# A change to a kernel

A Trainium2 kernel in Tile for eight cores. Each change is traced through the code before it is run; then its result is given, and at the end why.

## The inputs

From the reference program:

~~~python
D_MODEL = 1024
BATCH = 1
SEQ = 256
DEPTH = 2
GRID_W = 64
CTX_LEN = 256
HEAD_DIM = 64
N_HEADS_A = 8
N_KV_A = 2
N_HEADS_B = 8
N_KV_B = 2
G_A = N_HEADS_A // N_KV_A
G_B = N_HEADS_B // N_KV_B
QA = N_HEADS_A * HEAD_DIM
KVA = N_KV_A * HEAD_DIM
QB = N_HEADS_B * HEAD_DIM
KVB = N_KV_B * HEAD_DIM
IN_PROJ_WIDTH = QA + 2 * KVA + QB + 2 * KVB
IN_SPLITS = (QA, QA + KVA, QA + 2 * KVA, QA + 2 * KVA + QB, QA + 2 * KVA + QB + KVB)
MIX_OUT_WIDTH = QA + QB
WINDOW = 128
Q_BLOCK = 128
ROPE_THETA = 10000.0
ATTN_SCALE = HEAD_DIM ** -0.5
CONV_WIDTH = 3
D_FF = 2816
N_EXPERTS = 8
TOP_K = 2
D_FF_EXPERT = 3584
N_ADA = 6
EPS = 1e-6
N_ATTN_LAYERS = (DEPTH + 1) // 2
N_CONV_LAYERS = DEPTH // 2
kernel_name = 'hybrid_dit_gqa_window_shortconv_moe'
_drawn_inputs = setup_float32
def setup_float32(seed: int = 0) -> dict:
    key = jax.random.key(0)
    ks = jax.random.split(key, 25)
    f32 = jnp.float32
    D = D_MODEL
    NE, NO = N_ATTN_LAYERS, N_CONV_LAYERS
    def nrm(k, shape, scale):
        return jax.random.normal(k, shape, f32) * scale
    return {
        'x': nrm(ks[0], (BATCH, SEQ, D), 1.0),
        'c': nrm(ks[1], (BATCH, D), 1.0),
        'ctx': nrm(ks[2], (BATCH, CTX_LEN, D), 1.0),
        'c_ctx': nrm(ks[3], (D,), 1.0),
        'ada_w': nrm(ks[4], (DEPTH, D, N_ADA * D), 0.5 * D ** -0.5),
        'ada_b': nrm(ks[5], (DEPTH, N_ADA * D), 0.01),
        'norm1_g': 1.0 + nrm(ks[6], (DEPTH, D), 0.05),
        'norm2_g': 1.0 + nrm(ks[7], (DEPTH, D), 0.05),
        'attn_w_in': nrm(ks[8], (NE, D, IN_PROJ_WIDTH), D ** -0.5),
        'attn_w_out': nrm(ks[9], (NE, MIX_OUT_WIDTH, D), MIX_OUT_WIDTH ** -0.5),
        'qnorm_a': 1.0 + nrm(ks[10], (NE, HEAD_DIM), 0.05),
        'knorm_a': 1.0 + nrm(ks[11], (NE, HEAD_DIM), 0.05),
        'qnorm_b': 1.0 + nrm(ks[12], (NE, HEAD_DIM), 0.05),
        'knorm_b': 1.0 + nrm(ks[13], (NE, HEAD_DIM), 0.05),
        'sink_b': nrm(ks[14], (NE, N_HEADS_B), 0.5),
        'ffn_w_gate': nrm(ks[15], (NE, D, D_FF), D ** -0.5),
        'ffn_w_up': nrm(ks[16], (NE, D, D_FF), D ** -0.5),
        'ffn_w_down': nrm(ks[17], (NE, D_FF, D), D_FF ** -0.5),
        'conv_w_in': nrm(ks[18], (NO, D, 3 * D), D ** -0.5),
        'conv_w': nrm(ks[19], (NO, CONV_WIDTH, D), CONV_WIDTH ** -0.5),
        'conv_w_out': nrm(ks[20], (NO, D, D), D ** -0.5),
        'router_w': nrm(ks[21], (NO, D, N_EXPERTS), D ** -0.5),
        'moe_w_gate': nrm(ks[22], (NO, N_EXPERTS, D, D_FF_EXPERT), D ** -0.5),
        'moe_w_up': nrm(ks[23], (NO, N_EXPERTS, D, D_FF_EXPERT), D ** -0.5),
        'moe_w_down': nrm(ks[24], (NO, N_EXPERTS, D_FF_EXPERT, D), D_FF_EXPERT ** -0.5),
    }
def setup_float32(seed=0):
    import zlib
    import numpy as np
    out = dict(_drawn_inputs(seed))
    spreads = {}
    factors = {'qnorm_a': 8.0, 'knorm_a': 8.0, 'qnorm_b': 8.0, 'knorm_b': 8.0, 'sink_b': 8.0}
    for name, (base, spread) in spreads.items():
        noise = np.random.default_rng([zlib.crc32(name.encode()), seed]).standard_normal(out[name].shape)
        drawn = base * np.exp(spread * noise) if base else spread * noise
        out[name] = jnp.asarray(drawn.astype(out[name].dtype))
    for name, factor in factors.items():
        out[name] = (out[name] * factor).astype(out[name].dtype)
    return out
def setup_inputs():
    return {k: jnp.asarray(v).astype(jnp.bfloat16) for k, v in setup_float32(0).items()}
~~~

## The kernel

This version passes the check below.

~~~python
import numpy as np
from concourse import mybir
import concourse.bass as bass
S8 = ("core_a", "core_b", "hbm")
BF = mybir.dt.bfloat16
F32 = mybir.dt.float32
I32 = mybir.dt.int32
ACTF = mybir.ActivationFunctionType
OP = mybir.AluOpType
AX = mybir.AxisListType
G8 = [list(range(8))]
EPS = 1e-6
NEG = -1.0e30
FT = [(0, 128), (128, 128), (256, 96)]
def input_shard_spec():
    return {
        "c": (None, S8),
        "c_ctx": (S8,),
        "ada_w": (None, S8, None),
        "attn_w_out": (None, None, S8),
        "ffn_w_gate": (None, None, S8),
        "ffn_w_up": (None, None, S8),
        "ffn_w_down": (None, S8, None),
        "conv_w": (None, None, S8),
        "conv_w_out": (None, None, S8),
        "router_w": (None, S8, None),
        "moe_w_gate": (None, S8, None, None),
        "moe_w_up": (None, S8, None, None),
        "moe_w_down": (None, S8, None, None),
    }
def rope_tables():
    half = 32
    inv = (10000.0 ** (-np.arange(0, half, 2, dtype=np.float32) / half)).astype(np.float32)
    tab = np.zeros((128, 2, 68), np.float32)
    for p in range(128):
        d = p % 64
        i = d // 2
        sgn = -1.0 if d % 2 == 0 else 1.0
        if i < 16:
            a = (np.arange(4, dtype=np.float32) * inv[i]).astype(np.float32)
            tab[p, 0, 0:4] = np.cos(a)
            tab[p, 1, 0:4] = sgn * np.sin(a)
        else:
            a = (np.arange(64, dtype=np.float32) * inv[i - 16]).astype(np.float32)
            tab[p, 0, 4:68] = np.cos(a)
            tab[p, 1, 4:68] = sgn * np.sin(a)
    return np.ascontiguousarray(tab.reshape(128, 136))
def const_bf():
    import ml_dtypes
    i = np.arange(128)
    ident = np.eye(128, dtype=np.float32)
    tri = (i[:, None] < i[None, :]).astype(np.float32)
    bd = (i[:, None] // 64 == i[None, :] // 64).astype(np.float32)
    return np.concatenate([ident, tri, bd], axis=1).astype(ml_dtypes.bfloat16)
def const_masks():
    import ml_dtypes
    i = np.arange(128)
    le = np.where(i[None, :] <= i[:, None], 0.0, NEG)
    ge = np.where(i[None, :] >= i[:, None], 0.0, NEG)
    b = np.concatenate([le, ge], axis=1)
    return np.concatenate([np.zeros_like(b), b], axis=0).astype(ml_dtypes.bfloat16)
def const_flags():
    f = np.zeros((2, 128, 4), np.float32)
    f[0, :, 0] = 1.0
    f[0, :, 2] = NEG
    f[1, :, 1] = 1.0
    return f.reshape(256, 4)
def kernel(tc, ins, outs):
    nc = tc.nc
    V, S, P, T, Y = nc.vector, nc.scalar, nc.gpsimd, nc.tensor, nc.sync
    out = outs[0]
    def gather(dst, src, pattern="R p f -> S p R f", kind="repeat"):
        with tc.collective(replica_groups=G8, shared_outs=[dst], sems=1) as cc:
            (recv,) = cc.sems
            inc = cc.remote_dma_broadcast_einops(dst, src, remote_sem=recv, **{kind: pattern})
            cc.wait_inc(recv, inc, acquire=[dst])
    def after(inst, gate):
        tc.add_manual_dep(inst.ins, gate.ins.name, mybir.DependencyInfo(mybir.DependencyClass.Sync, mybir.DependencyReason.DATA), reason="phase")
    def load(out, in_, gate=None, eng=Y):
        i = eng.dma_start(out=out, in_=in_)
        if gate is not None:
            after(i, gate)
        return i
    rope_d = nc.inline_tensor(rope_tables(), name="rope_tab")
    cbf_d = nc.inline_tensor(const_bf(), name="const_bf")
    msk_d = nc.inline_tensor(const_masks(), name="const_msk")
    flg_d = nc.inline_tensor(const_flags(), name="const_flg")
    with tc.sbuf_pool(name="big", bufs=1) as bigp, tc.sbuf_pool(name="sb", bufs=1) as pool, tc.psum_pool(name="ps", bufs=7) as pp, tc.psum_pool(name="pw", bufs=1) as pw, tc.manual_schedule(engines={mybir.EngineType.PE, mybir.EngineType.Activation, mybir.EngineType.DVE, mybir.EngineType.SP}):
        def big(shape, dt, name, kb):
            return bigp.tile(shape, dt, name=name, offset=int(kb * 1024))
        def rcv(shape=(128, 8, 256), dt=BF, name="rcv"):
            small = shape[2] < 64
            return pool.tile(list(shape), dt, name=name, tag="rcs" if small else "rcv", bufs=2)
        def snd():
            return pool.tile([128, 8, 256], BF, name="snd", tag="snd", bufs=2)
        def sb(shape, dt, name, **kw):
            return pool.tile(shape, dt, name=name, **kw)
        def bank(dt=F32):
            return pp.tile([128, 512 if dt == F32 else 1024], dt, name="bank", tag="bank")
        wgv = ins["moe_w_gate"][0, 0].rearrange("(k p) f -> p k f", p=128)
        wuv = ins["moe_w_up"][0, 0].rearrange("(k p) f -> p k f", p=128)
        wdv = ins["moe_w_down"][0, 0].rearrange("(f p) d -> p f d", p=128)
        SLOTS = [0, 1, 2, 3, 4, 13, 14, 15, 16, 17, 12, 11, 8, 9, 10, 5, 6, 7, 0, 1, 2]
        chunks = {}
        halves = [0]
        def stream(n, gate=None):
            for _ in range(n):
                g, sub = divmod(halves[0], 6)
                half, kind = divmod(sub, 3) if g < 6 else ((0, 0), (0, 1), (1, 0), (1, 1), (0, 2), (1, 2))[sub]
                i = 3 * g + kind
                halves[0] += 1
                if not half:
                    chunks[i] = big([128, 4, 1024] if kind == 2 else [128, 8, 512], BF, "wch%d" % i, 8 * SLOTS[i])
                w = chunks[i]
                if kind == 2:
                    step = 1 if halves[0] == 42 else 2
                    for f in range(2 * half, 2 * half + 2, step):
                        load(w[:, f:f + step], wdv[:, 4 * g + f:4 * g + f + step, :], gate)
                else:
                    o = g * 512 + half * 256
                    load(w[:, :, half * 256:half * 256 + 256], (wgv, wuv)[kind][:, :, o:o + 256], gate)
        c2 = sb([128, 2], BF, "c2")
        ada = [big([128, 6144], BF, "ada0", 64), big([128, 6144], BF, "ada1", 76)]
        cbf = sb([128, 384], BF, "cbf")
        xx = big([128, 4, 1024], BF, "xx", 88)
        vecs = sb([128, 128], BF, "vecs")
        win = big([128, 8, 320], BF, "win", 112)
        w3 = ins["attn_w_in"][0].rearrange("(k p) n -> p k n", p=128)
        pv = V.partition_id()
        load(c2[:, 0:1], ins["c"][0, :].rearrange("(p o) -> p o", o=1))
        load(c2[:, 1:2], ins["c_ctx"][:].rearrange("(p o) -> p o", o=1), eng=S)
        S.preload_act_table_set("natural_log_exp_and_others")
        load(ada[0][:, 0:2048], ins["ada_w"][0, :, 0:2048])
        for t in range(2):
            load(xx[:, 2 + t, :], ins["x"][0, t * 128:(t + 1) * 128, :])
        pid = Y.partition_id()
        isb = pid // 4
        kvo = (pid // 2) * 64 + isb * 640
        load(vecs[0:96, :], ins["ada_b"][:, :].rearrange("l (g p) -> (l g) p", p=128))
        load(vecs[96:112, :], ins["norm1_g"][:, :].rearrange("l (g p) -> (l g) p", p=128))
        load(vecs[112:128, :], ins["norm2_g"][:, :].rearrange("l (g p) -> (l g) p", p=128))
        ec = sb([128, 2], F32, "ec")
        S.activation(ec[:], c2[:], ACTF.Exp, scale=-1.0)
        load(cbf[:], cbf_d[:, :], eng=S)
        ident, tri, bdiag = [cbf[:, i * 128:(i + 1) * 128] for i in range(3)]
        zer = sb([128, 512], BF, "zer")
        P.memset(zer[:], 0.0)
        epsc = sb([128, 1], F32, "epsc")
        P.memset(epsc[:], EPS)
        ones = sb([128, 128], BF, "ones")
        P.memset(ones[:], 1.0)
        onesf = sb([128, 128], F32, "onesf")
        P.memset(onesf[:], 1.0)
        mhalf = sb([128, 2], F32, "mhalf")
        P.memset(mhalf[:], -0.5)
        iota1 = sb([128, 256], BF, "iota1")
        P.iota(iota1[:], pattern=[[1, 256]], base=1, channel_multiplier=0, allow_small_or_imprecise_dtypes=True)
        wb = pw.tile([128, 512], F32, name="wb")
        def warm(n):
            for _ in range(n):
                T.matmul(wb[:, 128:512], zer[:, 0:128], zer[:, 0:384], start=True, stop=True)
        V.tensor_scalar(ec[:], ec[:], 1.0, None, op0=OP.add)
        V.reciprocal(ec[:], ec[:])
        sc2 = sb([128, 2], BF, "sc2")
        V.tensor_tensor(sc2[:], c2[:], ec[:], op=OP.mult)
        sc2p = sb([128, 40], BF, "sc2p")
        P.memset(sc2p[:], 0.0)
        V.tensor_copy(sc2p[:, 0:1], sc2[:, 0:1])
        e1s = sb([128, 32], F32, "e1s")
        warm(6)
        for g in range(16):
            T.matmul(wb[:, 2 * g:2 * g + 2], ada[0][:, g * 128:(g + 1) * 128], sc2[:], start=True, stop=True)
        g1 = V.tensor_copy(e1s[:], wb[:, 0:32])
        e1r = rcv((128, 8, 32), F32, name="e1r")
        gather(e1r[:], e1s[:])
        identf = sb([128, 128], F32, "identf")
        tpv = bank(BF)
        warm(5)
        T.transpose(tpv[:, 0:128], vecs[:], ident)
        warm(7)
        load(win[:, :, 0:128], w3[:, :, bass.ds(pid * 128 + isb * 256, 128)], g1)
        load(xx[:, 0:2, :], ins["ctx"][0].rearrange("(t p) d -> p t d", p=128), g1)
        load(win[:, :, 128:192], w3[:, :, bass.ds(kvo + 512, 64)], g1)
        load(win[:, :, 256:320], w3[:, :, bass.ds(kvo + 640, 64)], g1)
        ropec = sb([128, 2, 68], F32, "ropec")
        load(ropec[:], rope_d[:, :].rearrange("p (t a) -> p t a", t=2), g1)
        nv = sb([4, 2, 64], BF, "nv")
        for i, n in enumerate(("qnorm_a", "qnorm_b", "knorm_a", "knorm_b")):
            load(nv[i:i + 1], ins[n][0:1, :].unsqueeze(1).to_broadcast([1, 2, 64]), g1)
        flg = sb([128, 4], F32, "flg")
        load(flg[:], flg_d[bass.ds(isb * 128, 128), :], g1)
        load(ada[0][:, 2048:4096], ins["ada_w"][0, :, 2048:4096], g1)
        load(ada[0][:, 4096:6144], ins["ada_w"][0, :, 4096:6144], g1)
        sink = sb([128, 2], BF, "sink")
        load(sink[:], ins["sink_b"][0:1, bass.ds((pid % 4) * 2, 2)].to_broadcast([128, 2]), g1)
        msk = sb([128, 2, 128], BF, "msk")
        load(msk[:], msk_d[bass.ds(isb * 128, 128), :].rearrange("p (a f) -> p a f", a=2), g1)
        wo = sb([128, 8, 128], BF, "wo")
        load(wo[:], ins["attn_w_out"][0].rearrange("(r p) n -> p r n", p=128), g1)
        cw3 = sb([3, 128], BF, "cw3")
        load(cw3[:], ins["conv_w"][0], g1)
        rw = sb([128, 8], BF, "rw")
        load(rw[:], ins["router_w"][0], g1)
        load(ada[1][:, 0:3072], ins["ada_w"][1, :, 0:3072], g1)
        load(ada[1][:, 3072:6144], ins["ada_w"][1, :, 3072:6144], g1)
        junk = big([128, 2, 1024], BF, "junk", 132)
        ssx = sb([128, 4], F32, "ssx")
        hT = big([128, 8, 512], BF, "hT", 104)
        rs = sb([128, 4], F32, "rs")
        dgx = big([128, 4, 128], BF, "dgx", 99)
        vT = sb([128, 128], F32, "vT")
        m0 = sb([128, 16, 2], F32, "m0")
        A0 = sb([128, 8, 2], F32, "A0")
        def stats(h):
            sl = slice(2 * h, 2 * h + 2)
            V.scalar_tensor_tensor(junk[:, 1], xx[:, 2 * h, :], 1.0, xx[:, 2 * h, :], op0=OP.mult, op1=OP.mult, accum_out=ssx[:, 2 * h:2 * h + 1])
            S.activation(junk[:, 0], xx[:, 2 * h + 1, :], ACTF.Square, accum_out=ssx[:, 2 * h + 1:2 * h + 2])
            S.activation(rs[:, sl], ssx[:, sl], ACTF.Ln, scale=1.0 / 1024, bias=epsc[:])
            S.activation(rs[:, sl], rs[:, sl], ACTF.Exp, scale=-0.5)
        def diags(h):
            for t in (2 * h, 2 * h + 1):
                V.tensor_scalar(dgx[:, t], ident, rs[:, t:t + 1], None, op0=OP.mult)
        def transp(h):
            tps = [bank() for _ in range(4)]
            for k in range(8):
                for t in range(2):
                    o = (k % 2) * 256 + t * 128
                    T.matmul(tps[k // 2][:, o:o + 128], xx[:, 2 * h + t, k * 128:(k + 1) * 128], dgx[:, 2 * h + t], start=True, stop=True)
            return tps
        def modulate(h, tps):
            j = 1 - h
            for k in range(8):
                src = tps[k // 2][:, (k % 2) * 256:(k % 2) * 256 + 256]
                dst = hT[:, k, 256 * h:256 * h + 256]
                if (k // 2) % 2:
                    S.activation(dst, src, ACTF.Identity, scale=A0[:, k, j:j + 1], bias=m0[:, k, j:j + 1])
                else:
                    V.tensor_scalar(dst, src, A0[:, k, j:j + 1], m0[:, k, j:j + 1], op0=OP.mult, op1=OP.add)
        stats(1)
        S.copy(identf[:], ident)
        V.tensor_copy(vT[:], tpv[:, 0:128])
        V.tensor_reduce(m0[:], e1r[:].rearrange("p r c -> p c r"), axis=AX.X, op=OP.add)
        V.tensor_tensor(m0[:], m0[:], vT[:, 0:16].unsqueeze(2).to_broadcast([128, 16, 2]), op=OP.add)
        diags(1)
        V.scalar_tensor_tensor(A0[:], m0[:, 8:16, :], 1.0, vT[:, 96:104].unsqueeze(2).to_broadcast([128, 8, 2]), op0=OP.add, op1=OP.mult)
        tps1 = transp(1)
        modulate(1, tps1)
        stats(0)
        nvs = sb([4, 128], BF, "nvs")
        nv2 = nv[:].rearrange("p h (i two) -> p (h i) two", two=2)
        nvs2 = nvs[:].rearrange("p (i two) -> p i two", two=2)
        for e in range(2):
            P.tensor_copy(nvs2[:, :, e], nv2[:, :, 1 - e])
        wsw = big([128, 8, 256], BF, "wsw", 140)
        w5 = win[:, :, 0:256].rearrange("p k (i two) -> p k i two", two=2)
        ws5 = wsw[:].rearrange("p k (i two) -> p k i two", two=2)
        for e in range(2):
            P.tensor_copy(ws5[:, :, 0:64, e], w5[:, :, 0:64, 1 - e])
        P.tensor_copy(win[:, :, 192:256], win[:, :, 128:192])
        for e in range(2):
            P.tensor_copy(ws5[:, :, 64:128, e], w5[:, :, 64:128, 1 - e])
        pa, pk, pc = bank(), bank(), bank()
        psq, psqw, pskw = pa[:, 0:256], pa[:, 256:512], pc[:, 0:256]
        psv = pc[:, 256:512]
        for k in range(8):
            T.matmul(psq, win[:, k, 0:128], hT[:, k, 256:512], start=(k == 0), stop=(k == 7))
        for k in range(8):
            T.matmul(psqw, wsw[:, k, 0:128], hT[:, k, 256:512], start=(k == 0), stop=(k == 7))
        sq = big([128, 3, 256], BF, "sq", 125)
        rn = big([128, 3, 256], F32, "rn", 126.5)
        tt = big([128, 4, 256], F32, "tt", 121)
        S.activation(sq[:, 0], psq, ACTF.Square)
        diags(0)
        cosT = big([128, 256], F32, "cosT", 117)
        sinT = big([128, 256], F32, "sinT", 118)
        for j, dst in enumerate((cosT, sinT)):
            P.tensor_tensor(dst[:].rearrange("p (r c) -> p r c", r=4), ropec[:, j, 0:4].unsqueeze(2).to_broadcast([128, 4, 64]),
                            ropec[:, j, 4:68].unsqueeze(1).to_broadcast([128, 4, 64]), op=OP.add)
        for k in range(8):
            T.matmul(pk[:, 256:512], win[:, k, 128:256], hT[:, k, 256:512], start=(k == 0), stop=(k == 7))
        tps0 = transp(0)
        for k in range(8):
            T.matmul(pskw, wsw[:, k, 128:256], hT[:, k, 256:512], start=(k == 0), stop=(k == 7))
        tpg = wb[:].bitcast(BF)
        T.transpose(tpg[:, 128:132], nv[:].rearrange("p h d -> p (h d)"), ident[0:4, 0:4])
        T.transpose(tpg[:, 132:136], nvs[:], ident[0:4, 0:4])
        for t in (2, 3):
            for k in range(8):
                T.matmul(psv[:, t * 64:t * 64 + 64], hT[:, k, t * 128:(t + 1) * 128], win[:, k, 256:320], start=(k == 0), stop=(k == 7))
        S.activation(sq[:, 1], pk[:, 256:512], ACTF.Square)
        modulate(0, tps0)
        gc = sb([128, 8], F32, "gc")
        V.tensor_copy(gc[:], tpg[:, 128:136])
        gsel = sb([128, 4], F32, "gsel")
        gc2 = gc[:].rearrange("p (x ab) -> p x ab", ab=2)
        V.tensor_scalar(gsel[:], gc2[:, :, 0], flg[:, 0:1], None, op0=OP.mult)
        V.scalar_tensor_tensor(gsel[:], gc2[:, :, 1], flg[:, 1:2], gsel[:], op0=OP.mult, op1=OP.add)
        pst = bank()
        T.matmul(pst[:, 0:256], bdiag, sq[:, 0], start=True, stop=True)
        T.matmul(pst[:, 256:512], bdiag, sq[:, 1], start=True, stop=True)
        V.scalar_tensor_tensor(tt[:, 0], psq, gsel[:, 0:1], cosT[:], op0=OP.mult, op1=OP.mult)
        V.scalar_tensor_tensor(tt[:, 1], psqw, gsel[:, 2:3], sinT[:], op0=OP.mult, op1=OP.mult)
        V.scalar_tensor_tensor(tt[:, 2], pk[:, 256:512], gsel[:, 1:2], cosT[:], op0=OP.mult, op1=OP.mult)
        V.scalar_tensor_tensor(tt[:, 3], pskw, gsel[:, 3:4], sinT[:], op0=OP.mult, op1=OP.mult)
        P.tensor_tensor(tt[:, 0], tt[:, 0], tt[:, 1], op=OP.add)
        V.tensor_tensor(tt[:, 2], tt[:, 2], tt[:, 3], op=OP.add)
        S.activation(rn[:, 0:2].rearrange("p a q -> p (a q)"), pst[:], ACTF.Ln, scale=1.0 / 64, bias=epsc[:])
        S.activation(rn[:, 0:2], rn[:, 0:2], ACTF.Exp, scale=-0.5)
        s8 = sb([128, 2], F32, "s8")
        V.tensor_scalar(s8[:], sink[:], flg[:, 1:2], flg[:, 2:3], op0=OP.mult, op1=OP.add)
        V.tensor_scalar(s8[:], s8[:], -1.0, None, op0=OP.mult)
        pkc = bank()
        for k in range(8):
            T.matmul(pkc[:, 0:256], win[:, k, 128:256], hT[:, k, 0:256], start=(k == 0), stop=(k == 7))
        S.activation(sq[:, 2], pkc[:, 0:256], ACTF.Square)
        for t in (0, 1):
            for k in range(8):
                T.matmul(psv[:, t * 64:t * 64 + 64], hT[:, k, t * 128:(t + 1) * 128], win[:, k, 256:320], start=(k == 0), stop=(k == 7))
        T.matmul(pst[:, 0:256], bdiag, sq[:, 2], start=True, stop=True)
        S.activation(rn[:, 2], pst[:, 0:256], ACTF.Ln, scale=1.0 / 64, bias=epsc[:])
        S.activation(rn[:, 2], rn[:, 2], ACTF.Exp, scale=-0.5)
        qT = big([128, 256], F32, "qT", 129.5)
        kT = big([128, 512], F32, "kT", 97)
        V.tensor_tensor(qT[:], tt[:, 0], rn[:, 0], op=OP.mult)
        V.tensor_tensor(kT[:, 256:512], tt[:, 2], rn[:, 1], op=OP.mult)
        V.scalar_tensor_tensor(kT[:, 0:256], pkc[:, 0:256], gsel[:, 1:2], rn[:, 2], op0=OP.mult, op1=OP.mult)
        vv = big([128, 4, 64], BF, "vv", 130.5)
        S.copy(vv[:].rearrange("p t d -> p (t d)"), psv)
        e1bs = sb([128, 32], F32, "e1bs")
        for g in range(16, 48):
            T.matmul(wb[:, g - 16:g + 24], ada[0][:, g * 128:(g + 1) * 128], sc2p[:], start=True, stop=True)
        gb = V.tensor_copy(e1bs[:], wb[:, 0:32])
        e1br = rcv((128, 8, 32), F32, name="e1br")
        gather(e1br[:], e1bs[:])
        wgu = big([128, 8, 704], BF, "wgu", 40)
        load(wgu[:, :, 0:352], ins["ffn_w_gate"][0].rearrange("(k p) n -> p k n", p=128), gb)
        load(wgu[:, :, 352:704], ins["ffn_w_up"][0].rearrange("(k p) n -> p k n", p=128), gb)
        mx = sb([128, 4], F32, "mx")
        pr = big([128, 4, 512], BF, "pr", 136)
        skb = big([128, 4, 64], F32, "skb", 131)
        rd = big([128, 256], F32, "rd", 132)
        pT = big([128, 4, 4, 128], BF, "pT", 100)
        sps = []
        for qt in range(2):
            two = [bank(), bank()]
            sps.extend(two)
            kt = 3 - qt
            for h in range(2):
                hp = slice(64 * h, 64 * h + 64)
                T.matmul(two[h][:], qT[hp, qt * 128:(qt + 1) * 128], kT[hp, :], start=True, stop=False)
            for h in range(2):
                T.matmul(two[h][:, kt * 128:(kt + 1) * 128], ident, msk[:, qt], start=False, stop=True)
        tpp = [bank(BF) for _ in range(3)]
        skd = sb([128, 4], F32, "skd")
        def u_max(u):
            c = slice(u, u + 1)
            g = V.reduce_max(mx[:, c], sps[u][:], axis=AX.X)
            V.scalar_tensor_tensor(mx[:, c], mx[:, c], -0.125, s8[:, u % 2:u % 2 + 1], op0=OP.mult, op1=OP.min)
            return g
        def u_exp(u):
            S.activation(pr[:, u], sps[u][:], ACTF.Exp, scale=0.125, bias=mx[:, u:u + 1])
        def q_sink(qt):
            sl = slice(2 * qt, 2 * qt + 2)
            S.activation(skd[:, sl], skd[:, sl], ACTF.Exp)
            P.tensor_copy(skb[:, sl], skd[:, sl].unsqueeze(2).to_broadcast([128, 2, 64]))
        def q_sub(qt):
            sl = slice(2 * qt, 2 * qt + 2)
            V.tensor_tensor(skd[:, sl], mx[:, sl], s8[:], op=OP.subtract)
        def u_tr(u):
            for kt in range(4):
                o = (u == 1) * 512 + kt * 128
                T.transpose(tpp[max(u - 1, 0)][:, o:o + 128], pr[:, u, kt * 128:(kt + 1) * 128], ident)
        def u_ev(u, copy, lo=0, hi=512):
            o = (u == 1) * 512
            copy(pT[:, u].rearrange("p k q -> p (k q)")[:, lo:hi], tpp[max(u - 1, 0)][:, o + lo:o + hi])
        def q_den0(qt):
            for h in range(2):
                T.matmul(pd[qt][64 * h:64 * h + 64, 0:128], skb[:, 2 * qt + h], identf[:], start=True, stop=False)
        def q_den(qt):
            for kt in range(4):
                for h in range(2):
                    T.matmul(pd[qt][64 * h:64 * h + 64, 0:128], ones[:, 0:64], pT[:, 2 * qt + h, kt, :], start=False, stop=(kt == 3))
        def q_pv(qt):
            for kt in range(4):
                for h in range(2):
                    T.matmul(po[64 * h:64 * h + 64, qt * 128:qt * 128 + 128], vv[:, kt, :], pT[:, 2 * qt + h, kt, :], start=(kt == 0), stop=(kt == 3))
        def q_rec(qt):
            qs = slice(qt * 128, qt * 128 + 128)
            S.activation(rd[:, qs], pd[qt][:, 0:128], ACTF.Ln)
            S.activation(rd[:, qs], rd[:, qs], ACTF.Exp, scale=-1.0)
        e1cs = sb([128, 48], F32, "e1cs")
        def e1c(lo, hi):
            for g in range(lo, hi):
                T.matmul(wb[:, g:g + 40], ada[1][:, g * 128:(g + 1) * 128], sc2p[:], start=True, stop=True)
        e1c(0, 24)
        stream(2, u_max(0))
        u_exp(0)
        u_max(1)
        u_tr(0)
        u_exp(1)
        e1c(24, 48)
        q_sub(0)
        u_max(2)
        u_tr(1)
        q_sink(0)
        u_exp(2)
        u_max(3)
        u_tr(2)
        u_exp(3)
        u_ev(0, V.tensor_copy)
        q_sub(1)
        u_ev(1, V.tensor_copy)
        po, pd = bank(), [bank(), bank()]
        q_den0(0)
        u_tr(3)
        q_sink(1)
        u_ev(2, V.tensor_copy)
        q_den(0)
        q_pv(0)
        u_ev(3, V.tensor_copy)
        q_rec(0)
        q_den0(1)
        q_den(1)
        q_pv(1)
        q_rec(1)
        S.preload_act_table_set("silu_and_others")
        e2s = pool.tile([128, 256], BF, name="e2s", tag="h1")
        mods = sb([128, 80], F32, "mods")
        m3 = mods[:].rearrange("p (j k) -> p j k", k=8)
        own = sb([128, 10], F32, "own")
        V.tensor_reduce(mods[:, 0:32], e1br[:].rearrange("p r c -> p c r"), axis=AX.X, op=OP.add)
        V.tensor_copy(e1cs[:], wb[:, 0:48])
        V.tensor_tensor(mods[:, 0:32], mods[:, 0:32], vT[:, 16:48], op=OP.add)
        xown = pool.tile([128, 2, 128], BF, name="xown", tag="h2")
        V.tensor_copy(xown[:], xx[:, 2:4, bass.ds(pv * 128, 128)])
        Bf = sb([128, 8, 32], BF, "Bf")
        P.memset(Bf[:], 0.0)
        V.tensor_copy(Bf[:, :, 0], m3[:, 1, :])
        for qt in range(2):
            qs = slice(qt * 128, qt * 128 + 128)
            ge2 = V.tensor_tensor(e2s[:, qs], po[:, qs], rd[:, qs], op=OP.mult)
        e2r = rcv(name="e2r")
        e1cr = rcv((128, 8, 48), F32, name="e1cr")
        with tc.collective(replica_groups=G8, shared_outs=[e2r[:], e1cr[:]], sems=2) as cc:
            inc = [cc.remote_dma_broadcast_einops(d, x, remote_sem=cc.sems[i], repeat="R p f -> S p R f") for i, (d, x) in enumerate(((e2r[:], e2s[:]), (e1cr[:], e1cs[:])))]
            cc.wait_inc(cc.sems[0], inc[0], acquire=[e2r[:]])
            cc.wait_inc(cc.sems[1], inc[1], acquire=[e1cr[:]])
        stream(1, ge2)
        V.tensor_copy(own[:, 0:4].unsqueeze(2), m3[:, 0:4, bass.ds(pv, 1)])
        vown = sb([128, 4], F32, "vown")
        V.tensor_copy(vown[:].unsqueeze(2), vT[:, 96:128].rearrange("p (j k) -> p j k", k=8)[:, :, bass.ds(pv, 1)])
        Afo = sb([128, 1], F32, "Afo")
        V.scalar_tensor_tensor(Afo[:], own[:, 2:3], 1.0, vown[:, 2:3], op0=OP.add, op1=OP.mult)
        xoT = sb([128, 256], BF, "xoT")
        warm(2)
        tp = bank(BF)
        for t in range(2):
            T.transpose(tp[:, t * 128:(t + 1) * 128], xown[:, t, :], ident)
        V.tensor_copy(xoT[:], tp[:, 0:256])
        T.transpose(tpg[:, 136:139], cw3[:], ident[0:3, 0:3])
        cw = sb([128, 3], F32, "cw")
        V.tensor_copy(cw[:], tpg[:, 136:139])
        dgw = sb([128, 3, 128], BF, "dgw")
        for j in range(3):
            V.tensor_scalar(dgw[:, j], ident, cw[:, j:j + 1], None, op0=OP.mult)
        bf6 = sb([128, 6], F32, "bf6")
        pbf = bank()
        for j in range(2):
            for i, (o, n) in enumerate(FT):
                for k in range(8):
                    T.matmul(pbf[0:n, 96 * j + 32 * i:96 * j + 32 * i + 32], wgu[:, k, 352 * j + o:352 * j + o + n], Bf[:, k, :], start=(k == 0), stop=(k == 7))
        for i, (o, n) in enumerate(FT):
            V.tensor_copy(bf6[0:n, i:6:3], pbf[0:n, 32 * i:192:96])
        warm(5)
        def residual(pm, gain, base, scale, name):
            xT = sb([128, 256], F32, "x" + name)
            V.scalar_tensor_tensor(xT[:], pm[:, 0:256], gain, base[:], op0=OP.mult, op1=OP.add)
            es = sb([128, 256], BF, "es" + name)
            ss = sb([128, 2], F32, "ss" + name)
            sqx = pool.tile([128, 256], BF, name="sqx", tag="sqx", bufs=2)
            g = V.tensor_scalar(es[:], xT[:], scale, None, op0=OP.mult)
            S.activation(sqx[:], xT[:], ACTF.Square)
            pl = bank()
            warm(4)
            for t in range(2):
                T.matmul(pl[:, t:t + 1], sqx[:, t * 128:(t + 1) * 128], ones[:, 0:1], start=True, stop=True)
            V.tensor_copy(ss[:], pl[:, 0:2])
            er = rcv(name="er" + name)
            sr = rcv((128, 8, 2), F32, name="sr" + name)
            with tc.collective(replica_groups=G8, shared_outs=[er[:], sr[:]], sems=2) as cc:
                inc = [cc.remote_dma_broadcast_einops(d[:], x[:], remote_sem=cc.sems[i], repeat="R p f -> S p R f") for i, (d, x) in enumerate(((er, es), (sr, ss)))]
                cc.wait_inc(cc.sems[0], inc[0], acquire=[er[:]])
                cc.wait_inc(cc.sems[1], inc[1], acquire=[sr[:]])
            warm(11)
            return xT, er, sr, g
        rgate = [None]
        def rstd_bcast(er):
            ms = pool.tile([128, 2], F32, name="ms", tag="ms", bufs=2)
            rgate[0] = V.tensor_reduce(ms[:], er[:].rearrange("p r c -> p c r"), axis=AX.X, op=OP.add)
            V.tensor_scalar(ms[:], ms[:], 1.0 / 1024, EPS, op0=OP.mult, op1=OP.add)
            P.tensor_tensor(ms[:], ms[:], mhalf[:], op=OP.pow)
            dg = pool.tile([128, 2, 128], F32, name="dg", tag="dg")
            V.tensor_tensor(dg[:], identf[:].unsqueeze(1).to_broadcast([128, 2, 128]), ms[:].unsqueeze(2).to_broadcast([128, 2, 128]), op=OP.mult)
            pb = bank()
            T.matmul(pb[:, 0:256], onesf[:], dg[:].rearrange("p t q -> p (t q)"), start=True, stop=True)
            r = pool.tile([128, 256], F32, name="rb", tag="rb")
            S.copy(r[:], pb[:, 0:256])
            return r
        pm = bank()
        for r in range(8):
            T.matmul(pm[:, 0:256], wo[:, r, :], e2r[:, r, :], start=(r == 0), stop=(r == 7))
        x1T, e3r, s3r, ge3 = residual(pm, own[:, 0:1], xoT, Afo[:], "1")
        wdn = big([128, 3, 1024], BF, "wdn", 51)
        load(wdn[:, 0:2, :], ins["ffn_w_down"][0, 0:256, :].rearrange("(k p) n -> p k n", p=128), ge3)
        load(wdn[0:96, 2, :], ins["ffn_w_down"][0, 256:352, :], ge3)
        wci = big([128, 8, 384], BF, "wci", 57)
        w4 = ins["conv_w_in"][0].rearrange("(k p) n -> p k n", p=128)
        for i in range(3):
            load(wci[:, :, i * 128:(i + 1) * 128], w4[:, :, bass.ds(pid * 128 + i * 1024, 128)], ge3)
        wco = sb([128, 8, 128], BF, "wco")
        load(wco[:], ins["conv_w_out"][0].rearrange("(k p) n -> p k n", p=128), ge3)
        V.tensor_reduce(mods[:, 32:80], e1cr[:].rearrange("p r c -> p c r"), axis=AX.X, op=OP.add)
        V.tensor_tensor(mods[:, 32:80], mods[:, 32:80], vT[:, 48:96], op=OP.add)
        V.tensor_copy(own[:, 4:10].unsqueeze(2), m3[:, 4:10, bass.ds(pv, 1)])
        Aco = sb([128, 2], F32, "Aco")
        V.scalar_tensor_tensor(Aco[:, 0:1], own[:, 5:6], 1.0, vown[:, 1:2], op0=OP.add, op1=OP.mult)
        V.scalar_tensor_tensor(Aco[:, 1:2], own[:, 8:9], 1.0, vown[:, 3:4], op0=OP.add, op1=OP.mult)
        Bc = sb([128, 8, 32], BF, "Bc")
        P.memset(Bc[:], 0.0)
        V.tensor_copy(Bc[:, :, 0], m3[:, 4, :])
        Am = sb([128, 8], F32, "Am")
        V.scalar_tensor_tensor(Am[:], m3[:, 8, :], 1.0, vT[:, 120:128], op0=OP.add, op1=OP.mult)
        rwf = sb([128, 8], F32, "rwf")
        V.tensor_copy(rwf[:], rw[:])
        rwA = sb([128, 8], F32, "rwA")
        V.tensor_scalar(rwA[:], rw[:], Aco[:, 1:2], None, op0=OP.mult)
        Bmo = sb([128, 128], F32, "Bmo")
        V.tensor_scalar(Bmo[:], onesf[:], own[:, 7:8], None, op0=OP.mult)
        e7s = sb([128, 154], F32, "e7s")
        h3 = lambda er, k: er[:, k, :]
        actT = sb([128, 3, 256], BF, "actT")
        fps = []
        for i, (o, n) in enumerate(FT):
            ps = bank()
            fps.append(ps)
            for j in range(2):
                for k in range(8):
                    T.matmul(ps[0:n, 256 * j:256 * j + 256], wgu[:, k, 352 * j + o:352 * j + o + n], h3(e3r, k), start=(k == 0), stop=(k == 7))
            if i == 0:
                r1 = rstd_bcast(s3r)
                stream(3, rgate[0])
        for i, (o, n) in enumerate(FT):
            gu = pool.tile([128, 2, 256], F32, name="gu", tag="gu", bufs=2)
            V.tensor_tensor(gu[0:n], fps[i][0:n, :].rearrange("p (j q) -> p j q", j=2), r1[0:n].unsqueeze(1).to_broadcast([n, 2, 256]), op=OP.mult)
            sg = pool.tile([128, 256], F32, name="sg", tag="sg", bufs=2)
            S.activation(sg[0:n], gu[0:n, 0], ACTF.Silu, bias=bf6[0:n, i:i + 1])
            V.scalar_tensor_tensor(actT[0:n, i], gu[0:n, 1], bf6[0:n, 3 + i:4 + i], sg[0:n], op0=OP.add, op1=OP.mult)
        e4s = snd()
        dps = [bank() for _ in range(4)]
        for i, (o, n) in ((0, FT[0]), (1, FT[1]), (2, FT[2])):
            for j in range(8):
                T.matmul(dps[j // 2][:, 256 * (j % 2):256 * (j % 2) + 256], wdn[0:n, i, j * 128:(j + 1) * 128], actT[0:n, i], start=(i == 0 and j % 2 == 0), stop=(i == 2 and j % 2 == 1))
        for jp in range(4):
            ge4 = (V.tensor_copy if jp % 2 else S.copy)(e4s[:, 2 * jp:2 * jp + 2].rearrange("p j q -> p (j q)"), dps[jp][:])
        e4r = rcv(name="e4r")
        gather(e4r[:], e4s[:], "R p S f -> S p R f", "rearrange")
        stream(1, ge4)
        warm(3)
        bc3 = sb([128, 3], F32, "bc3")
        pb = bank()
        for j in range(3):
            for k in range(8):
                T.matmul(pb[:, 32 * j:32 * j + 32], wci[:, k, 128 * j:128 * j + 128], Bc[:, k, :], start=(k == 0), stop=(k == 7))
        V.tensor_copy(bc3[:], pb[:, 0:96:32])
        T.matmul(wb[:, 48:56], Bmo[:], rwf[:], start=True, stop=True)
        V.tensor_copy(e7s[:, 146:154], wb[:, 48:56])
        warm(6)
        pm = bank()
        for r in range(8):
            mm = T.matmul(pm[:, 0:256], ident, e4r[:, r, :], start=(r == 0), stop=(r == 7))
            if r == 0:
                stream(1, mm)
        x2T, e5r, s5r, ge5 = residual(pm, own[:, 3:4], x1T, Aco[:, 0:1], "2")
        stream(1, ge5)
        cps = [bank(), bank(), bank()]
        for j in (1, 2, 0):
            for k in range(8):
                T.matmul(cps[j][:, 0:256], wci[:, k, 128 * j:128 * j + 128], h3(e5r, k), start=(k == 0), stop=(k == 7))
                if j == 2 and k == 4:
                    r2 = rstd_bcast(s5r)
                    stream(3, rgate[0])
        gu1 = pool.tile([128, 2, 256], F32, name="gu1", tag="gu", bufs=2)
        gu2 = pool.tile([128, 2, 256], F32, name="gu2", tag="gu", bufs=2)
        tcg, tu, tb = gu1[:, 0], gu1[:, 1], gu2[:, 0]
        z = pool.tile([128, 256], BF, name="z", tag="h2")
        V.tensor_tensor(tcg, cps[1][:, 0:256], r2[:], op=OP.mult)
        S.activation(tcg, tcg, ACTF.Identity, bias=bc3[:, 1:2])
        V.tensor_tensor(tu, cps[2][:, 0:256], r2[:], op=OP.mult)
        V.scalar_tensor_tensor(z[:], tu, bc3[:, 2:3], tcg, op0=OP.add, op1=OP.mult)
        V.tensor_tensor(tb, cps[0][:, 0:256], r2[:], op=OP.mult)
        warm(3)
        pz = bank()
        T.matmul(pz[:, 0:256], dgw[:, 1], z[:], start=True, stop=False)
        T.matmul(pz[:, 1:256], dgw[:, 0], z[:, 0:255], start=False, stop=False)
        T.matmul(pz[:, 0:255], dgw[:, 2], z[:, 1:256], start=False, stop=True)
        e6s = pool.tile([128, 256], BF, name="e6s", tag="h1")
        ge6 = V.scalar_tensor_tensor(e6s[:], tb, bc3[:, 0:1], pz[:, 0:256], op0=OP.add, op1=OP.mult)
        e6r = rcv(name="e6r")
        gather(e6r[:], e6s[:])
        stream(1, ge6)
        warm(11)
        pm = bank()
        for r in range(8):
            mm = T.matmul(pm[:, 0:256], wco[:, r, :], e6r[:, r, :], start=(r == 0), stop=(r == 7))
            if r == 0:
                stream(1, mm)
        x3T = pool.tile([128, 256], F32, name="x3T", tag="x1")
        V.scalar_tensor_tensor(x3T[:], pm[:, 0:256], own[:, 6:7], x2T[:], op0=OP.mult, op1=OP.add)
        x3b = sb([128, 256], BF, "x3b")
        V.tensor_copy(x3b[:], x3T[:])
        x3q = pool.tile([128, 256], BF, name="x3q", tag="sqx", bufs=2)
        S.activation(x3q[:], x3T[:], ACTF.Square)
        warm(3)
        tp = bank(BF)
        for t in range(2):
            T.transpose(tp[:, t * 128:(t + 1) * 128], x3b[:, t * 128:(t + 1) * 128], ident)
        S.copy(e7s[:, 0:128].bitcast(BF), tp[:, 0:256])
        pl = bank()
        for t in range(2):
            T.matmul(pl[:, 8 * t:8 * t + 8], x3T[:, t * 128:(t + 1) * 128], rwA[:], start=True, stop=True)
            T.matmul(pl[:, 16 + t:17 + t], x3q[:, t * 128:(t + 1) * 128], ones[:, 0:1], start=True, stop=True)
        V.tensor_copy(e7s[:, 128:144], pl[:, 0:16])
        ge7 = V.tensor_scalar(e7s[:, 144:146], pl[:, 16:18], 1.0 / 1024, EPS / 8, op0=OP.mult, op1=OP.add)
        e7r = rcv((128, 8, 154), F32, name="e7r")
        gather(e7r[:], e7s[:])
        stream(36 - halves[0], ge7)
        warm(11)
        dgg = pool.tile([128, 2, 128], F32, name="dgg", tag="dg")
        V.tensor_scalar(dgg[:, 0], identf[:], own[:, 9:10], None, op0=OP.mult)
        pg = bank()
        T.matmul(pg[:, 0:128], onesf[:], dgg[:, 0], start=True, stop=True)
        warm(5)
        g2r = sb([128, 128], F32, "g2r")
        V.tensor_copy(g2r[:], pg[:, 0:128])
        L = sb([128, 26], F32, "L")
        r3 = sb([128, 2], F32, "r3")
        V.tensor_reduce(r3[:], e7r[:, :, 144:146].rearrange("p r c -> p c r"), axis=AX.X, op=OP.add)
        P.tensor_tensor(r3[:], r3[:], mhalf[:, 0:2], op=OP.pow)
        V.tensor_reduce(L[:], e7r[:, :, 128:154].rearrange("p r c -> p c r"), axis=AX.X, op=OP.add)
        lg = sb([128, 2, 8], F32, "lg")
        top = sb([128, 2, 8], F32, "top")
        for t in range(2):
            V.scalar_tensor_tensor(lg[:, t], L[:, 8 * t:8 * t + 8], r3[:, t:t + 1], L[:, 18:26], op0=OP.mult, op1=OP.add)
        le = sb([128, 2], F32, "le")
        V.tensor_copy(le[:].unsqueeze(2), lg[:, :, bass.ds(pv, 1)])
        for t in range(2):
            V.max(top[:, t], lg[:, t])
        sel = sb([128, 2], BF, "sel")
        V.tensor_tensor(sel[:], le[:], top[:, :, 1], op=OP.is_ge)
        gt = sb([128, 2], F32, "gt")
        V.tensor_tensor(gt[:], top[:, :, 0], top[:, :, 1], op=OP.add)
        V.scalar_tensor_tensor(gt[:], gt[:], -0.5, le[:], op0=OP.mult, op1=OP.add)
        S.activation(gt[:], gt[:], ACTF.Tanh)
        pyx = [bank() for _ in range(3)]
        gath = [bank() for _ in range(4)]
        for b in gath[0:3]:
            T.matmul(b[:], zer[0:1, 0:128], zer[0:1, :], start=True, stop=True)
        for b in pyx[1:]:
            T.matmul(b[:], zer[0:1, 0:128], zer[0:1, :], start=True, stop=False)
        pos = gath[3][:, 0:3]
        T.matmul(pos[:, 0:1], tri, sel[:, 0:1], start=True, stop=True)
        T.matmul(pos[:, 1:2], tri, sel[:, 1:2], start=True, stop=False)
        T.matmul(pos[:, 1:2], ones[:], sel[:, 0:1], start=False, stop=True)
        T.matmul(pos[:, 2:3], ones[:], sel[:, 0:1], start=True, stop=False)
        T.matmul(pos[:, 2:3], ones[:], sel[:, 1:2], start=False, stop=True)
        warm(4)
        ps1 = sb([128, 2], F32, "ps1")
        cnt = sb([128, 3], I32, "cnt")
        cntf = sb([128, 2], F32, "cntf")
        V.scalar_tensor_tensor(ps1[:], pos[:, 0:2], 1.0, sel[:], op0=OP.add, op1=OP.mult)
        V.tensor_scalar(cnt[:, 0:1], pos[:, 2:3], 1.0, None, op0=OP.max)
        NS = 256
        Pr = sb([128, 2, NS], BF, "Pr")
        Pg = sb([128, 2, NS], BF, "Pg")
        for t in range(2):
            V.tensor_scalar(Pr[:, t], iota1[:, 0:NS], ps1[:, t:t + 1], r3[:, t:t + 1], op0=OP.is_equal, op1=OP.mult)
        def count_reg(eng, col, idx, top):
            v = nc.values_load(cnt[0:1, col:col + 1], engines=(eng.engine,), min_val=1, max_val=top, skip_runtime_bounds_check_because="made by max or add from a count of 256 tokens")
            reg = eng.shape_register(idx)
            eng.move_shape([reg], [[(1, v)]])
            return reg
        sreg, areg, vreg0 = count_reg(T, 0, 0, 256), count_reg(S, 0, 0, 256), count_reg(V, 0, 0, 256)
        hg = pool.tile([128, 8, 256], BF, name="hg", tag="hg")
        for kp in range(4):
            ps = gath[kp]
            for kk in range(2):
                k = 2 * kp + kk
                for t in range(2):
                    T.matmul(ps[:, kk * 256:kk * 256 + NS].shape_from_register(sreg), e7r[:, k, t * 64:(t + 1) * 64].bitcast(BF), Pr[:, t].shape_from_register(sreg), start=(t == 0), stop=(t == 1))
            for kk in range(2):
                k = 2 * kp + kk
                if kp % 2:
                    V.tensor_scalar(hg[:, k].shape_from_register(vreg0), ps[:, kk * 256:kk * 256 + NS].shape_from_register(vreg0), Am[:, k:k + 1], m3[:, 7, k:k + 1], op0=OP.mult, op1=OP.add)
                else:
                    S.activation(hg[:, k].shape_from_register(areg), ps[:, kk * 256:kk * 256 + NS].shape_from_register(areg), ACTF.Identity, scale=Am[:, k:k + 1], bias=m3[:, 7, k:k + 1])
        warm(2)
        V.tensor_scalar(cntf[:, 0:1], cnt[:, 0:1], 128.5, 511.0, op0=OP.is_ge, op1=OP.mult)
        V.tensor_scalar(cnt[:, 1:2], cntf[:, 0:1], 1.0, None, op0=OP.add)
        V.tensor_scalar(cntf[:, 1:2], cnt[:, 0:1], -12.0, 900.0, op0=OP.mult, op1=OP.add)
        V.tensor_scalar(cnt[:, 2:3], cntf[:, 1:2], 1.0, 384.0, op0=OP.max, op1=OP.min)
        V.tensor_scalar(gt[:], gt[:], 0.5, 0.5, op0=OP.mult, op1=OP.add)
        for t in range(2):
            V.tensor_scalar(Pg[:, t], iota1[:, 0:NS], ps1[:, t:t + 1], gt[:, t:t + 1], op0=OP.is_equal, op1=OP.mult)
        gub = gath[0:3]
        py = [gath[3]] + pyx
        wreg = None
        ysb = pool.tile([128, 2, 1024], BF, name="ysb", tag="snd", bufs=2)
        P.memset(ysb[:, 1, :], 0.0)
        ats = {}
        def gate_up(n):
            g, f = divmod(n, 4)
            wg, wu = chunks[3 * g], chunks[3 * g + 1]
            ps = gub[n % 3]
            for j, w in enumerate((wg, wu)):
                for k in range(8):
                    T.matmul(ps[:, 256 * j:256 * j + 256].shape_from_register(sreg), w[:, k, f * 128:(f + 1) * 128], hg[:, k, 0:256].shape_from_register(sreg), start=(k == 0), stop=(k == 7))
            sg = pool.tile([128, NS], F32, name="sgm", tag="sg", bufs=2)
            S.activation(sg[:], ps[:, 0:NS], ACTF.Silu)
            at = pool.tile([128, NS], BF, name="atm", tag="atm", bufs=4)
            V.tensor_tensor(at[:], ps[:, 256:256 + NS], sg[:], op=OP.mult)
            ats[n] = at
        def down(n, hhs=(0, 1)):
            g, f = divmod(n, 4)
            wd, at = chunks[3 * g + 2], ats[n]
            for hh in hhs:
                T.matmul(py[hh][:], at[:, 0:128], wd[:, f, hh * 512:(hh + 1) * 512], start=(n == 0), stop=(n == 27))
                T.matmul(py[2 + hh][:].shape_from_register(wreg), at[:, 128:256], wd[:, f, hh * 512:(hh + 1) * 512].shape_from_register(wreg), start=False, stop=(n == 27))
        for n in range(28):
            if n >= 20:
                for _ in range(2):
                    T.matmul(wb[:, 128:512].shape_from_register(freg), zer[:, 0:128], zer[:, 0:384].shape_from_register(freg), start=True, stop=True)
            gate_up(n)
            if n == 1:
                wreg = count_reg(T, 1, 1, 512)
                freg = count_reg(T, 2, 2, 384)
                PgT = pool.tile([128, 2, 256], BF, name="PgT", tag="rb")
                tp = wb[:].bitcast(BF)
                for s in range(2):
                    for t in range(2):
                        T.transpose(tp[:, s * 256 + t * 128:s * 256 + t * 128 + 128], Pg[:, t, s * 128:(s + 1) * 128], ident)
                V.tensor_copy(PgT[:].rearrange("p s q -> p (s q)"), tp[:, 0:512])
            if n == 2:
                vreg = count_reg(V, 1, 0, 512)
            if 2 <= n < 26:
                down(n - 2)
            if n == 5:
                stream(6)
        for n in (24, 25, 26):
            down(n)
        e8a = pool.tile([128, 2, 8, 128], BF, name="e8a", tag="snd", bufs=2)
        e9a = pool.tile([128, 2, 8, 128], BF, name="e9a", tag="hg")
        e8r = pool.tile([128, 2, 8, 128], BF, name="e8r", tag="rcv", bufs=2)
        x4 = pool.tile([128, 2, 128], F32, name="x4", tag="dg")
        e9s = sb([128, 2, 128], BF, "e9s")
        for hh in range(2):
            down(27, (hh,))
        for hh in range(2):
            cs = slice(hh * 512, hh * 512 + 512)
            (V.tensor_copy if hh else S.copy)(ysb[:, 0, cs], py[hh][:])
            V.tensor_copy(ysb[:, 1, cs].shape_from_register(vreg), py[2 + hh][:].shape_from_register(vreg))
        for hh in range(2):
            cs = slice(hh * 512, hh * 512 + 512)
            for t in range(2):
                ps = bank()
                T.matmul(ps[:], PgT[:, 0, t * 128:(t + 1) * 128], ysb[:, 0, cs], start=True, stop=False)
                T.matmul(ps[:].shape_from_register(wreg), PgT[:, 1, t * 128:(t + 1) * 128], ysb[:, 1, cs].shape_from_register(wreg), start=False, stop=True)
                (V.tensor_copy if t else S.copy)(e8a[:, t, 4 * hh:4 * hh + 4, :], ps[:].rearrange("p (j d) -> p j d", j=4))
        with tc.collective(replica_groups=G8, shared_outs=[e8r[:, 0], e8r[:, 1]], sems=2) as cc:
            inc = [cc.remote_dma_broadcast_einops(e8r[:, t], e8a[:, t], remote_sem=cc.sems[t], rearrange="R p S f -> S p R f") for t in range(2)]
            for t in range(2):
                cc.wait_inc(cc.sems[t], inc[t], acquire=[e8r[:, t]])
        warm(11)
        for t in range(2):
            pm = bank()
            for r in range(8):
                T.matmul(pm[:, 0:128], ident, e8r[:, t, r, :], start=(r == 0), stop=(r == 7))
            V.tensor_tensor(x4[:, t], pm[:, 0:128], g2r[:], op=OP.mult)
            V.tensor_tensor(e9s[:, t], x4[:, t], e7s[:, t * 64:t * 64 + 64].bitcast(BF), op=OP.add)
        with tc.collective(replica_groups=G8, shared_outs=[e9a[:, 0], e9a[:, 1]], sems=2) as cc:
            inc = [cc.remote_dma_broadcast_einops(e9a[:, t], e9s[:, t], remote_sem=cc.sems[t], repeat="R p d -> S p R d") for t in range(2)]
            for t in range(2):
                cc.wait_inc(cc.sems[t], inc[t], acquire=[e9a[:, t]])
        for t in range(2):
            Y.dma_start(out=out[0, t * 128:(t + 1) * 128, :], in_=e9a[:, t].rearrange("p r d -> p (r d)"))
~~~

## The check

Each version is built for the chip and then run in the instruction-level simulator with its race detector on. The run must end, and the outputs must be finite and agree with the reference within bounds. A version can fail by a data race, a semaphore race, a deadlock, NaN or inf, wrong values, a read of memory that it has not written, or a refusal by the build. The simulator fills memory that was never written with NaN and refuses most reads of bytes that still belong to an earlier tile. Tile gives a tile its slot at its first write; tiles of one tag take their slots in the order in which the code first writes them, while other ready work may be reordered; a deadlock over slots is found when the kernel is built.

## Change 1, to the kernel above

~~~diff
--- before.py
+++ after.py
@@ -51,20 +51,20 @@
     ident = np.eye(128, dtype=np.float32)
     tri = (i[:, None] < i[None, :]).astype(np.float32)
     bd = (i[:, None] // 64 == i[None, :] // 64).astype(np.float32)
-    return np.concatenate([ident, tri, bd], axis=1).astype(ml_dtypes.bfloat16)
+    c = np.concatenate([ident, tri, bd], axis=1).astype(ml_dtypes.bfloat16)
+    return np.concatenate([c, rope_tables().view(ml_dtypes.bfloat16)], axis=1)
 def const_masks():
     import ml_dtypes
     i = np.arange(128)
     le = np.where(i[None, :] <= i[:, None], 0.0, NEG)
     ge = np.where(i[None, :] >= i[:, None], 0.0, NEG)
     b = np.concatenate([le, ge], axis=1)
-    return np.concatenate([np.zeros_like(b), b], axis=0).astype(ml_dtypes.bfloat16)
-def const_flags():
+    m = np.concatenate([np.zeros_like(b), b], axis=0).astype(ml_dtypes.bfloat16)
     f = np.zeros((2, 128, 4), np.float32)
     f[0, :, 0] = 1.0
     f[0, :, 2] = NEG
     f[1, :, 1] = 1.0
-    return f.reshape(256, 4)
+    return np.concatenate([m, f.reshape(256, 4).view(ml_dtypes.bfloat16)], axis=1)
 def kernel(tc, ins, outs):
     nc = tc.nc
     V, S, P, T, Y = nc.vector, nc.scalar, nc.gpsimd, nc.tensor, nc.sync
@@ -81,10 +81,8 @@
         if gate is not None:
             after(i, gate)
         return i
-    rope_d = nc.inline_tensor(rope_tables(), name="rope_tab")
     cbf_d = nc.inline_tensor(const_bf(), name="const_bf")
     msk_d = nc.inline_tensor(const_masks(), name="const_msk")
-    flg_d = nc.inline_tensor(const_flags(), name="const_flg")
     with tc.sbuf_pool(name="big", bufs=1) as bigp, tc.sbuf_pool(name="sb", bufs=1) as pool, tc.psum_pool(name="ps", bufs=7) as pp, tc.psum_pool(name="pw", bufs=1) as pw, tc.manual_schedule(engines={mybir.EngineType.PE, mybir.EngineType.Activation, mybir.EngineType.DVE, mybir.EngineType.SP}):
         def big(shape, dt, name, kb):
             return bigp.tile(shape, dt, name=name, offset=int(kb * 1024))
@@ -121,7 +119,7 @@
                     load(w[:, :, half * 256:half * 256 + 256], (wgv, wuv)[kind][:, :, o:o + 256], gate)
         c2 = sb([128, 2], BF, "c2")
         ada = [big([128, 6144], BF, "ada0", 64), big([128, 6144], BF, "ada1", 76)]
-        cbf = sb([128, 384], BF, "cbf")
+        cbf = sb([128, 656], BF, "cbf")
         xx = big([128, 4, 1024], BF, "xx", 88)
         vecs = sb([128, 128], BF, "vecs")
         win = big([128, 8, 320], BF, "win", 112)
@@ -143,6 +141,7 @@
         S.activation(ec[:], c2[:], ACTF.Exp, scale=-1.0)
         load(cbf[:], cbf_d[:, :], eng=S)
         ident, tri, bdiag = [cbf[:, i * 128:(i + 1) * 128] for i in range(3)]
+        ropec = cbf[:, 384:656].bitcast(F32).rearrange("p (t a) -> p t a", t=2)
         zer = sb([128, 512], BF, "zer")
         P.memset(zer[:], 0.0)
         epsc = sb([128, 1], F32, "epsc")
@@ -182,19 +181,17 @@
         load(xx[:, 0:2, :], ins["ctx"][0].rearrange("(t p) d -> p t d", p=128), g1)
         load(win[:, :, 128:192], w3[:, :, bass.ds(kvo + 512, 64)], g1)
         load(win[:, :, 256:320], w3[:, :, bass.ds(kvo + 640, 64)], g1)
-        ropec = sb([128, 2, 68], F32, "ropec")
-        load(ropec[:], rope_d[:, :].rearrange("p (t a) -> p t a", t=2), g1)
+        load(ada[0][:, 2048:4096], ins["ada_w"][0, :, 2048:4096], g1)
         nv = sb([4, 2, 64], BF, "nv")
         for i, n in enumerate(("qnorm_a", "qnorm_b", "knorm_a", "knorm_b")):
             load(nv[i:i + 1], ins[n][0:1, :].unsqueeze(1).to_broadcast([1, 2, 64]), g1)
-        flg = sb([128, 4], F32, "flg")
-        load(flg[:], flg_d[bass.ds(isb * 128, 128), :], g1)
-        load(ada[0][:, 2048:4096], ins["ada_w"][0, :, 2048:4096], g1)
         load(ada[0][:, 4096:6144], ins["ada_w"][0, :, 4096:6144], g1)
+        mskf = sb([128, 264], BF, "mskf")
+        load(mskf[:], msk_d[bass.ds(isb * 128, 128), :], g1)
+        msk = mskf[:, 0:256].rearrange("p (a f) -> p a f", a=2)
+        flg = mskf[:, 256:264].bitcast(F32)
         sink = sb([128, 2], BF, "sink")
         load(sink[:], ins["sink_b"][0:1, bass.ds((pid % 4) * 2, 2)].to_broadcast([128, 2]), g1)
-        msk = sb([128, 2, 128], BF, "msk")
-        load(msk[:], msk_d[bass.ds(isb * 128, 128), :].rearrange("p (a f) -> p a f", a=2), g1)
         wo = sb([128, 8, 128], BF, "wo")
         load(wo[:], ins["attn_w_out"][0].rearrange("(r p) n -> p r n", p=128), g1)
         cw3 = sb([3, 128], BF, "cw3")
~~~

### Trace

1. Hunks in the diff's order.
   - `const_bf` appends `rope_tables()` viewed as bf16 columns.
   - `const_masks` absorbs the flags, and `const_flags` goes.
   - The inline tensors `rope_d` and `flg_d` go.
   - `cbf` grows from [128, 384] to [128, 656] BF.
   - `ropec` becomes an F32 view of `cbf[:, 384:656]`.
   - The `ropec` tile and its load go. The load of `ada[0][:, 2048:4096]` moves ahead of the `nv` loads.
   - The `flg` and `msk` tiles become views of a new `mskf` [128, 264] BF. Its load sits after the last `ada[0]` load and before `sink`.
   - No PSUM bank, pool tag, collective or semaphore line is edited.

2. Host shapes of the first table. `rope_tables` returns a contiguous (128, 136) float32 array: 2 x 68 values a row. The view as a 2-byte type gives (128, 272). The constants are three 128-wide blocks, (128, 384). The concatenation is (128, 656), which equals the new `cbf` tile and `cbf_d[:, :]`. `rope_tables` stands above `const_bf`, and `ml_dtypes` is imported inside the function.

3. Host shapes of the second table. `b` is (128, 256), and `m` is (256, 256). `f.reshape(256, 4).view(...)` is (256, 8). The result is (256, 264). Rows 0 to 127 hold the zero masks with f[0], that is (1, 0, NEG, 0). Rows 128 to 255 hold `b` with f[1], that is (0, 1, 0, 0). The old loads both took `bass.ds(isb * 128, 128)`, and so does the new one, so cores 0-3 and 4-7 receive the same pairs as before.

4. Do the views name the right bytes? `cbf[:, 384:656]` starts at byte 768 of the row and is 544 bytes long, or 136 floats. The F32 row pitch is 656 / 2 = 328 and the start 192, both whole. `rearrange("p (t a) -> p t a", t=2)` gives [128, 2, 68], matching `ropec[:, j, 0:4]` and `ropec[:, j, 4:68]`. `mskf[:, 256:264]` starts at byte 512, is 4 floats long, and its row of 264 makes 132 floats. Columns 0, 1 and 2 are read as `flg[:, 0:1]`, `[:, 1:2]` and `[:, 2:3]`. The Trainium skill on SBUF asks an operand to start at a multiple of its element size; 768 and 512 are multiples of 4, on tile bases padded to 32 bytes.

5. Are the operands legal? `ropec` is read by `P.tensor_tensor` from SBUF with broadcasts in later dimensions, as before. `flg` serves as a [128, 1] F32 scalar on DVE beside inputs starting at partition 0, so no second start quadrant appears. `s8` takes two pointer scalars, both F32. `msk[:, qt]` is 128 contiguous bf16 columns at column 0 or 128 of `mskf`, used as moving operand over 128 partitions. The three slices for `ident`, `tri` and `bdiag` keep their column numbers. All later uses slice an access pattern, just as `ident` was already sliced.

6. Do the low halves of floats matter when carried as bf16? Some cosine mantissas will look like a bf16 NaN in the low half. Who reads them as bf16? Only the DMA `load(cbf[:], cbf_d[:, :], eng=S)`, whose source and destination are both bf16, so no cast is requested and it is a byte copy. The engine readers of columns 384 to 655 are the two `P.tensor_tensor` calls through the F32 bitcast, which see finite cosines and sines. The transposes and matmuls read columns 0 to 383 only. NEG's low half is 0xF2CA, a finite bf16. On the printed lines no arithmetic meets a NaN; whether a checker looks at DMA payloads is not shown.

7. Removed waits. The old `ropec` load carried gate `g1`; the new bytes come with the ungated `cbf` load on the Activation queue. `g1` was a phase gate, not protection of those bytes: `cbf` is a fresh tile in pool `sb` with no earlier holder. Is the rope read ordered after that DMA? `ropec` derives from tile `cbf`, so the Pool instruction depends on that tile's write, as `T.transpose(..., ident)` does. The existing `e7s[:, 0:128].bitcast(BF)` already carries tile dependencies through a bitcast.

8. Moved and new loads on SP. The order is now: `win` v columns, `ada[0][2048:4096]`, four `nv` rows, `ada[0][4096:6144]`, `mskf`, `sink`, `wo`. First reader of columns 2048 and up of `ada[0]`: `for g in range(16, 48)`, well below. First reader of `flg`: the `gsel` lines; of `msk`: the score matmuls; of `nv`: the `P.tensor_copy` into `nvs`. Every load precedes its reader in code. Could a cycle arise? Each moved load is gated on `g1`, which reads `wb[:, 0:32]` after the 16 matmuls fed by `ada[0][:, 0:2048]`; none of those needs a load behind the gate. `isb` exists before `mskf` is loaded.

9. Overlap in the fixed area: the `ada[0]` load keeps its tile and range, columns 2048 to 4095. `wgu`, `wdn` and `wci` at 40 to 63 KiB end below 64 KiB.

10. Space per partition with 32-byte padding. Before: `cbf` 768 + `ropec` 544 + `flg` 32 + `msk` 512 = 1856 bytes. After: `cbf` 1312 + `mskf` 544 = 1856. The pool's total is unchanged.

11. Leftover names: `rope_d`, `flg_d` and `const_flags` have no remaining use. `msk` and `flg` are bound before `sink`, ahead of every use.

12. No fault follows from the lines. The riskiest new access is the F32 read of `ropec` out of a bf16 tile, closed by the even offsets (384, 656) and by the `cbf` load that writes all 656 columns. The remaining doubt is NaN-looking bf16 bits in transit. Forecast: it passes.

Verdict before the run: it passes the check (chance of passing: 88 in 100).

### Result

The version produced NaN or inf.

~~~text
concourse.bass_interp.WorkerFailure: Worker process crashed during simulation: 1 (exit code 1), 2 (exit code 1), 3 (exit code 1), 4 (exit code 1), 5 (exit code 1), 6 (exit code 1), 8 (exit code 1)
Worker 1 raised bass_rust.NonfiniteError: const_bf has 280 nan elements, 0.3334603658536585%
(The other workers' errors are in this exception's `raised`, and on stderr.)
~~~

## Trying a fix

The message says that `const_bf`, the tensor behind `cbf_d`, has 280 NaN elements, 0.3335 percent: 280 of 128 x 656 = 83968 bf16 elements. The blocks `ident`, `tri` and `bd` hold only 0 and 1, so the NaNs are in the 272 columns that `rope_tables().view(ml_dtypes.bfloat16)` appended. There the low half of a float32 cosine or sine counts as an element of its own, and some have every exponent bit set. Step 6 left this open. The likely point is the `cbf` load, which precedes any F32 read. The repair can declare the shared table in a type in which every element is finite. As float32 the rope values are themselves, and a pair of finite bf16 constants stays finite, since the upper one supplies the exponent. `const_msk` needs no such change: its appended halves are 0, 0x3F80, 0xF149 and 0xF2CA, all finite in bf16.

~~~diff
--- before.py
+++ after.py
@@ -53,5 +53,5 @@
     bd = (i[:, None] // 64 == i[None, :] // 64).astype(np.float32)
     c = np.concatenate([ident, tri, bd], axis=1).astype(ml_dtypes.bfloat16)
-    return np.concatenate([c, rope_tables().view(ml_dtypes.bfloat16)], axis=1)
+    return np.concatenate([c.view(np.float32), rope_tables()], axis=1)
 def const_masks():
     import ml_dtypes
@@ -120,5 +120,5 @@
         c2 = sb([128, 2], BF, "c2")
         ada = [big([128, 6144], BF, "ada0", 64), big([128, 6144], BF, "ada1", 76)]
-        cbf = sb([128, 656], BF, "cbf")
+        cbf = sb([128, 328], F32, "cbf")
         xx = big([128, 4, 1024], BF, "xx", 88)
         vecs = sb([128, 128], BF, "vecs")
@@ -141,6 +141,7 @@
         S.activation(ec[:], c2[:], ACTF.Exp, scale=-1.0)
         load(cbf[:], cbf_d[:, :], eng=S)
-        ident, tri, bdiag = [cbf[:, i * 128:(i + 1) * 128] for i in range(3)]
-        ropec = cbf[:, 384:656].bitcast(F32).rearrange("p (t a) -> p t a", t=2)
+        cbb = cbf[:, 0:192].bitcast(BF)
+        ident, tri, bdiag = [cbb[:, i * 128:(i + 1) * 128] for i in range(3)]
+        ropec = cbf[:, 192:328].rearrange("p (t a) -> p t a", t=2)
         zer = sb([128, 512], BF, "zer")
         P.memset(zer[:], 0.0)
~~~

Host and tile shapes agree: 192 floats of packed constants plus 136 rope floats make 328, still 1312 bytes a partition. Packed pairs such as 0x3F803F80, 0x3F800000 and the subnormal 0x00003F80 are finite, and the DMA copies them unchanged. The bf16 readers now go through a bitcast of `cbf[:, 0:192]`, as the readers of `e7r` do. The remaining risk is a fault hidden behind the first, perhaps in the moved loads; it looks small. Chance of passing: 90 in 100.

The patched version passed the check.

The run confirms that no NaN is reported once the table is declared float32, with `const_msk` left as it was; it does not show which instruction raised the error. The bytes stored and copied are the same, so the patch quiets the check by a correct declaration rather than curing a wrong result. The merged loads are all kept. The patched version was not run on a chip. The printed lines show no other place to mend.

## Why change 1 failed

The deciding rule: finiteness is judged in the dtype of the view that reads an operand, and the `cbf` load reads `const_bf` as bf16 with no bitcast. The first kernel met it with a separate F32 `rope_d`.

Cosines just below 1 break it in bf16. At i = 12, `inv[i]` is 1e-3, so at position 1 the cosine is 1 minus about 5e-7, roughly 8 units of 2^-24. That is 0x3F7FFFF8, whose low half 0xFFF8 is a bf16 NaN, repeated on four partitions.

On a chip nothing is harmed, and only the checker objects: a bf16 to bf16 DMA requests no cast, and engines read those columns only as F32.

The trace in hindsight. Step 6 holds but stops short. It reached the place, saying "Some cosine mantissas will look like a bf16 NaN in the low half", and showed that "no arithmetic meets a NaN", but left open whether DMA payloads are checked. The printed check lists NaN or inf as a failure, so that question had to be settled there. No size was put on the risk either. The entries of `np.cos(a)` at small angles were computable: 1e-3 alone settles that NaN patterns are certain, in a table that every core loads.

The false step is 12. Its "No fault follows from the lines" names the question that step 6 left open only as a remaining doubt and does not settle it, and the F32 read that it calls the riskiest access was sound. It ranked a certain event as a leftover doubt, and 88 was too high. Step 6's 0xF2CA for the flag's low half is right and finite, and the patched version passes with `const_msk` still declared bf16. The space sum of 1856 bytes in step 10 and the offsets in step 4 recount correctly.

To carry over. When constants of two dtypes are packed into one inline tensor, work out whether the bit patterns are finite in the dtype of every view that reads them, the loading DMA's included, because this simulator rejects NaN there even if the engines read them only through a bitcast. Float32 cosines that lie 1 to 127 units of 2^-24 below 1 have low halves that are bf16 NaNs.
